# A change to a kernel

A Trainium2 kernel in raw Bass. Each change is traced through the code before it is run; then its result is given, and at the end why.

## The inputs

From the reference program:

~~~python
D_MODEL = 1024
BATCH = 1
SEQ = 512
DEPTH = 2
N_MIXERS = 2
N_RWKV = (DEPTH + N_MIXERS - 1) // N_MIXERS
N_MLA = DEPTH // N_MIXERS
NORM_EPS = 1e-6
RWKV_HEAD = 64
RWKV_HEADS = D_MODEL // RWKV_HEAD
DECAY_LORA = 64
ICLR_LORA = 64
VRES_LORA = 32
GATE_LORA = 160
GN_EPS = 64e-5
MLA_HEADS = 16
QK_NOPE = 64
QK_ROPE = 32
V_HEAD = 64
Q_LORA = 384
KV_LORA = 256
ROPE_THETA = 10000.0
Q_BLOCK = 128
N_EXPERTS = 16
EXPERT_FF = 1024
EC_CAPACITY = 2
kernel_name = 'hybrid_rwkv7_mla_ecmoe_encoder'
~~~

The reference program's inputs, by name, type and shape:

~~~text
x: float32 [1, 512, 1024]
positions: int32 [1, 512]
norm_mix_g: float32 [2, 1024]
norm_ffn_g: float32 [2, 1024]
rw_mu: float32 [1, 6, 1024]
rw_wr: float32 [1, 1024, 1024]
rw_wk: float32 [1, 1024, 1024]
rw_wv: float32 [1, 1024, 1024]
rw_wo: float32 [1, 1024, 1024]
rw_w0: float32 [1, 2, 1024]
rw_w1: float32 [1, 2, 1024, 64]
rw_w2: float32 [1, 2, 64, 1024]
rw_a0: float32 [1, 2, 1024]
rw_a1: float32 [1, 2, 1024, 64]
rw_a2: float32 [1, 2, 64, 1024]
rw_g1: float32 [1, 1024, 160]
rw_g2: float32 [1, 160, 1024]
rw_kk: float32 [1, 1024]
rw_ka: float32 [1, 1024]
rw_rk: float32 [1, 16, 64]
rw_gn_g: float32 [1, 1024]
rw_gn_b: float32 [1, 1024]
rw_v0: float32 [0, 1024]
rw_v1: float32 [0, 1024, 32]
rw_v2: float32 [0, 32, 1024]
mla_w_in: float32 [1, 1024, 672]
mla_q_norm_g: float32 [1, 384]
mla_kv_norm_g: float32 [1, 256]
mla_w_uq: float32 [1, 384, 1536]
mla_w_ukv: float32 [1, 256, 2048]
mla_q_head_g: float32 [1, 96]
mla_k_head_g: float32 [1, 96]
mla_w_o: float32 [1, 1024, 1024]
moe_router: float32 [2, 1024, 16]
moe_w_gate: float32 [2, 16, 1024, 1024]
moe_w_up: float32 [2, 16, 1024, 1024]
moe_w_down: float32 [2, 16, 1024, 1024]
~~~

## The kernel

This version passes the check below. Parts that the changes do not touch are left out, as marked.

~~~python
from contextlib import ExitStack
import numpy as np
import concourse.bass as bass
from concourse import mybir
F32 = mybir.dt.float32
I32 = mybir.dt.int32
ALU = mybir.AluOpType
ACT = mybir.ActivationFunctionType
AX = mybir.AxisListType.X
P = 128
D = 1024
S = 512
NT = S // P
ND = D // P
# ... lines 15 to 33 left out
NE = 16
FF = 1024
CAP = 2 * S // NE
# ... lines 37 to 41 left out
class Jobs:
    def __init__(self, order, count=(0,) * NB):
        self.at, self.count = {}, list(count)
        for name, bank in order:
            self.count[bank] += 1
            self.at[name] = (bank, self.count[bank])
    def __getitem__(self, name):
        return self.at[name]
def trunk(nc, a):
    with ExitStack() as ctx:
        sem = lambda name: ctx.enter_context(nc.semaphore(name))
# ... lines 53 to 63 left out
        def place(start):
            at = [start]
            def take(*shape):
                n = int(np.prod(shape))
                v = arena[:, at[0]:at[0] + n]
                at[0] += n
                assert at[0] <= ARENA, at[0]
# ... lines 71 to 75 left out
            take.at = at
# ... lines 77 to 88 left out
        AFTER_H = common.at[0]
# ... lines 90 to 101 left out
        assert pre.at[0] <= ARENA - (3 * ND * S + 4 * S)
# ... lines 103 to 122 left out
        blocks_at = body.at[0]
        blocks = [[body(2, NT, CH) for _ in range(2)] for _ in range(LEVELS)]
        Um = [body(2, NT, CH) for _ in range(2)]
        inverse_at = body.at[0]
# ... lines 127 to 130 left out
        assert over.at[0] <= body.at[0]
# ... lines 132 to 134 left out
        assert over.at[0] <= blocks_at + LEVELS * 2 * S
# ... lines 136 to 138 left out
        assert body.at[0] <= ARENA - (3 * ND * S + 4 * S), (body.at[0], ARENA - (3 * ND * S + 4 * S))
# ... lines 140 to 150 left out
        rstd4 = tiny(4)
        iota_s = tiny(CAP)
        proj = place(AFTER_H + D)
        wo_sb = proj(ND, D)
        assert proj.at[0] <= RING0
# ... lines 156 to 160 left out
        xeT = moe(ND, 2 * CAP)
        hidT = [moe(ND, CAP) for _ in range(2)]
# ... lines 163 to 167 left out
        pick = moe(NT, 2 * CAP)
        pick_gate = moe(NT, 2 * CAP)
        assert moe.at[0] <= RING0 - CHUNK
        aff = tiny(NT * (NE + 2)).rearrange("p (t e) -> p t e", t=NT)
        slot = tiny(NT * (NE + 2)).rearrange("p (t e) -> p t e", t=NT)
# ... lines 173 to 175 left out
        affT, workT, maskT, cumT = fin(S), fin(S), fin(S), fin(S)
        assert fin.at[0] >= proj.at[0]
        lgT, router_pad, sel, gcol = fin(S), fin(ND, 32), fin(NE), fin(ND)
        top8 = fin(8)
        logit = fin(NT, NE)
        iota_i = fin(CAP).bitcast(I32)
        token_i = fin(NT).bitcast(I32)
        assert fin.at[0] <= RING0 - ND * NE
        router_sb = arena[:, RING0 - ND * NE:RING0].rearrange("p (k n) -> p k n", k=ND)
# ... lines 185 to 190 left out
        assert inp.at[0] <= mla.at[0]
# ... lines 192 to 223 left out
        free = [sem(f"bank_free{b}") for b in range(NB)]
# ... lines 225 to 240 left out
        state_ready = [sem(f"state_ready{d}") for d in range(2)]
        keys_added, corrections_added, parts_added = sem("keys_added"), sem("corrections_added"), sem("parts_added")
        ycen_ready = sem("y_centred")
        ysq_ready = sem("y_squares")
        yvar_ready = sem("y_variance")
        yrstd_ready = sem("y_rstd")
        ynorm_ready = sem("y_normed")
        x_ready = sem("x_ready")
        router_ready = sem("router_ready")
        logit_ready = sem("logit_ready")
        exp_ready = sem("exp_ready")
        aff_ready = sem("aff_ready")
# ... lines 253 to 258 stand in the diff
        crstd_ready = sem("crstd_ready")
        cnorm_ready = sem("cnorm_ready")
        red_ready = sem("angles_reduced")
        trig_ready = sem("trig_ready")
        freq_ready = sem("freq_ready")
        krstd_ready = sem("krstd_ready")
        k_ready = sem("k_ready")
        qksq_ready = sem("qksq_ready")
        qkss_ready = sem("qkss_ready")
        qkrstd_ready = sem("qkrstd_ready")
        qk_ready = sem("qk_ready")
        max_ready = sem("max_ready")
        prob_ready = sem("prob_ready")
        banks = full + free
        norm_sems = banks + [sq_ready, rstd_ready, h_ready]
        inputs_sems = banks + [mix_ready, gate_ready]
        prep_sems = banks + [cols_ready, ksq_ready, knorm_clamped, knorm_root, cum_ready, exps_ready, operands_ready]
# ... lines 276 to 282 stand in the diff
        arrive = sem("arrive")
        arrive_sp = sem("arrive_sp")
        go = {e: sem(f"go_{e}") for e in ("pe", "act", "dve", "sp")}
        ld_x = sem("ld_x")
        ld_x2 = sem("ld_x2")
        ld_gain = [sem(f"ld_gain{n}") for n in range(4)]
        ld_vec = sem("ld_vec")
        ld_lora = sem("ld_lora")
        ld_pair = sem("ld_pair")
        ld_gate = sem("ld_gate")
        y_stored, ld_y = sem("y_stored"), sem("ld_y")
        ld_wo = [sem(f"ld_wo{n}") for n in range(2)]
# ... lines 295 to 307 left out
        ld_rows = [sem(f"ld_rows{n}") for n in range(2)]
        block = ctx.enter_context(nc.Block())
        def meet(eng, name):
            eng.drain().then_inc(arrive_sp if name == "sp" else arrive, 1)
            eng.wait_ge(go[name], 1)
            eng.sem_clear(go[name])
        def meet_pool(pool, used, names=("pe", "act", "dve")):
            pool.drain()
            pool.wait_ge(arrive, 3)
            pool.sem_clear(arrive)
            if "sp" in names:
                pool.wait_ge(arrive_sp, 1)
                pool.sem_clear(arrive_sp)
            numbers = sorted(s.num for s in used)
            while numbers:
                n = 1
                while n < len(numbers) and numbers[n] == numbers[0] + n:
                    n += 1
                pool.sem_clear(range(numbers[0], numbers[0] + n))
                numbers = numbers[n:]
            for n in names:
                pool.sem_inc(go[n], 1)
# ... lines 330 to 338 left out
        def job_read(eng, jobs, name):
            b, n = jobs[name]
            eng.wait_ge(free[b], n)
        norm_jobs = Jobs([(k, k) for k in range(ND)])
# ... lines 343 to 353 left out
        def norm_pool(pool):
# ... lines 355 to 357 left out
            nc.gpsimd.tensor_tensor(rstd4, ssum, mhalf[:, 0:4], ALU.pow).then_inc(rstd_ready, 1)
        def norm_dve(dve, n):
            dve.wait_ge(ld_gain[n], 16)
            dve.wait_ge(rstd_ready, 1)
            for t in range(NT):
                nc.vector.scalar_tensor_tensor(h_tok[:, t, :], x_sb[:, t, :], rstd4[:, t:t + 1], gain_row,
# ... lines 364 to 375 left out
        pre_jobs = Jobs([("cols", 0), ("w", 1), ("a", 2), ("ga", 3), ("gb", 4)])
# ... lines 377 to 430 left out
        half = [slice(n * CH, (n + 1) * CH) for n in range(2)]
# ... lines 432 to 470 left out
        order = []
        for u in range(NPAIR):
            order += [(("LR", 0, h, u), 2 + h) for h in range(2)] + [(("L", h, u), 6 + h) for h in range(2)]
            order += [(("LR", 1, h, u), 4 + h) for h in range(2)]
            order += [(("bonus", u), 6), (("vt", u), 7), (("at0", u), 0), (("bt0", u), 1)]
            order += [(("MR", 0, h, u), 2 + h) for h in range(2)]
            order += [(("kt0", u), 6), (("at1", u), 7), (("bt1", u), 0), (("kt1", u), 1)]
            order += [(("MR", 1, h, u), 4 + h) for h in range(2)]
            more = u < NPAIR - 1
            for piece in FILL[:4] if more else []:
                order += prep_jobs(piece, u)
            order += [(("yT", u), 7)] if u else []
            order += [(("x0", 0, u), 6), (("x0", 1, u), 7)]
            order += prep_jobs(FILL[4], u) if more else []
            for lv in range(LEVELS):
                order += [(("X", lv, d, u), 2 * d) for d in range(2)]
                if lv < LAST:
                    order += [(("T", lv, d, u), 2 * d) for d in range(2)]
                order += [(("U", lv, d, u), {0: (4, 0), LAST: (0, 4)}.get(lv, (4, 5))[d]) for d in range(2)]
            order += [(("PQ", d, h, u), 2 * d + h) for d in range(2) for h in range(2)]
            order += [(("N", d, u), 4 + d) for d in range(2)]
            order += [(("ZM", d, p, u), 2 * d + p) for d in range(2) for p in range(2)]
            order += [(("v", u), 7)] if more else []
            order += [(("g", u), 6), (("y", 0, u), 0), (("y", 1, u), 1)]
        rj = Jobs(order + [(("yT", NPAIR), 7)])
# ... lines 496 to 498 left out
        pj = Jobs(alone + [(("v", 0), 6)])
        def bc(v, *shape):
            return v.to_broadcast(list(shape))
# ... lines 502 to 504 left out
        token = lambda c: slice(c * CH, (c + 1) * CH)
# ... lines 506 to 553 left out
        def prep_cols(dve, pair):
            nc.vector.tensor_copy(pc.unsqueeze(2), cols.rearrange("p (g q) -> p g q", q=ND)[:, :, bass.ds(pair, 1)])
# ... lines 556 to 558 left out
        def prep_dve(dve, piece, jb, u, par):
# ... lines 560 to 599 left out
            if piece[0] == "ops" and 2 in piece[2]:
# ... lines 601 to 605 left out
                nc.vector.tensor_copy(end_dec[par][:, d, :].unsqueeze(2), end)
# ... lines 607 to 630 left out
        def across(pe, kind, st, d, u):
            bs = [open_job(pe, rj, (kind, d, h, u)) for h in range(2)]
            for m in range(NT):
                for p in range(2):
                    c = 2 * m + p
                    last = [nc.tensor.matmul(bs[h][half[p], m * P:(m + 1) * P], st[half[h], token(c)],
# ... lines 637 to 645 left out
        def inverse_step(pe, name, there, lands, st, mv):
            open_job(pe, rj, name)
            v = two_banks(name)
            for m in range(NT):
                for h in range(2):
                    for p in range(2):
                        q = swapped(p, h, there)
                        last = nc.tensor.matmul(v[swapped(p, h, lands), h, token(m)], st(q, h, m), mv(q, h, m), start=True, stop=True)
            last.then_inc(full[rj[name][0]], 1)
        def within(pe, name, w, st, mv):
            b = open_job(pe, rj, name)
            for h in range(2):
                for m in range(NT):
                    for p in range(2):
                        o = (h * NT + m) * w
                        last = nc.tensor.matmul(b[half[p], o:o + w], st(half[p], h, m), mv(half[p], h, m), start=True, stop=True)
            last.then_inc(full[rj[name][0]], 1)
        def pairs_pe(pe):
            for u in range(NPAIR):
# ... lines 665 to 763 left out
                for d in range(2):
                    job_read(pe, rj, ("U", LEVELS - 1, d, u))
                    job_read(pe, rj, ("x0", d, u))
                    job_read(pe, rj, (f"at{d}", u))
# ... lines 768 to 825 left out
                def out_part(mv, st, first):
                    for h in range(2):
                        for m in range(NT):
                            for q in half:
                                last = nc.tensor.matmul(ys[h][q, token(m)], st(q, h, m), mv(q, h, m), start=(first and m == 0),
# ... lines 831 to 955 left out
        def pairs_pool(pool):
            for u in range(NPAIR):
                def take_blocks(lv, d):
                    nc.gpsimd.tensor_tensor(blocks[lv][d].rearrange("p h m j -> p (h m) j"), LRB[d].rearrange("p h m a j -> p (h m) a j")[:, :, 0, :],
                                            bc(level_mask[:, lv, :].unsqueeze(1), P, 2 * NT, CH), ALU.mult).then_inc(blocks_ready, 1)
                for d in range(2):
# ... lines 962 to 965 left out
                    nc.gpsimd.tensor_tensor(Um[d].rearrange("p h m j -> p (h m) j"), blocks[0][d].rearrange("p h m j -> p (h m) j"),
                                            bc(eye.unsqueeze(1), P, 2 * NT, CH), ALU.add).then_inc(blocks_ready, 1)
# ... lines 968 to 973 left out
        def y_centre(dve):
# ... lines 975 to 978 left out
            nc.vector.tensor_tensor(y3, y3, bc(stat.unsqueeze(2), P, 8, HEAD), ALU.subtract).then_inc(ycen_ready, 1)
# ... lines 980 to 982 left out
        def y_scale(dve, n):
            dve.wait_ge(yrstd_ready, n)
            nc.vector.tensor_tensor(ysq.rearrange("p (g v) -> p g v", v=HEAD), y3, bc(rstd8.unsqueeze(2), P, 8, HEAD), ALU.mult).then_inc(ynorm_ready, 1)
# ... lines 986 to 997 left out
        def pairs_dve(dve):
            for u in range(NPAIR):
                more = u < NPAIR - 1
                def masked(kind, d, dst):
                    for h in range(2):
                        name = (kind, d, h, u)
                        b = job_full(dve, rj, name)
                        nc.vector.tensor_tensor(dst[:, h, :, 0:2, :].rearrange("p m a j -> p m (a j)"), b[:, :].rearrange("p (m x) -> p m x", m=NT),
                                                bc(strict_incl[d].rearrange("p a j -> p (a j)").unsqueeze(1), P, NT, P), ALU.mult).then_inc(free[rj[name][0]], 1)
# ... lines 1007 to 1009 left out
                for h in range(2):
                    name = ("L", h, u)
                    b = job_full(dve, rj, name)
                    nc.vector.tensor_tensor(Tm[:, h].rearrange("p d (m j) -> p d m j", j=CH), b[:, :].rearrange("p (d m j) -> p d m j", d=2, j=CH),
                                            bc(lower4.unsqueeze(2), P, 2, NT, CH), ALU.mult).then_inc(free[rj[name][0]], 1)
# ... lines 1015 to 1023 left out
                for lv in range(LEVELS):
                    for d in range(2):
                        name = ("X", lv, d, u)
                        job_full(dve, rj, name)
                        nc.vector.tensor_tensor(Xm[d].rearrange("p (h m) j -> p h m j", h=2), two_banks(name).rearrange("p h (m j) -> p h m j", j=CH),
                                                bc(eye.unsqueeze(1).unsqueeze(1), P, 2, NT, CH), ALU.add).then_inc(free[rj[name][0]], 1)
# ... lines 1030 to 1050 left out
                for d in range(2):
                    for p in range(2):
                        name = ("ZM", d, p, u)
                        b = job_full(dve, rj, name)[:, :].rearrange("p (m a j) -> p m a j", m=NT, a=2)
                        nc.vector.tensor_tensor(ZM[d][:, p, :, 1, :], b[:, :, 1, :], bc(eye.unsqueeze(1), P, NT, CH), ALU.add)
# ... lines 1056 to 1078 left out
        order = []
        for t in range(NT):
            order += [(("out", t, z), (2 * t + z) % 4) for z in range(2)]
            order += [(("tr", t, i), 4 + i) for i in range(2)] + [(("lg", t), 6 + t % 2)]
        order += [("sel", 0), ("at", 1), ("st", 2)]
        ojs = [Jobs(order, rj.count), Jobs(order)]
        tile = lambda t: slice(t * P, (t + 1) * P)
        def out_pe(pe, n):
            oj = ojs[n]
            pe.wait_ge(ld_wo[n], 16)
            def out(t, z, ks=range(ND)):
                b = open_job(pe, oj, ("out", t, z)) if 0 in ks else ps[oj[("out", t, z)][0]]
# ... lines 1091 to 1093 left out
                if ND - 1 in ks:
                    last.then_inc(full[oj[("out", t, z)][0]], 1)
            def turn_x(t):
                pe.wait_ge(x_ready, t + 1)
                for i in range(2):
                    b = open_job(pe, oj, ("tr", t, i))
# ... lines 1100 to 1102 left out
            def logits(t):
                for i in range(2):
                    job_read(pe, oj, ("tr", t, i))
                b = open_job(pe, oj, ("lg", t))
                for k in range(ND):
                    g = slice(k % 4 * 32, k % 4 * 32 + 32)
# ... lines 1109 to 1111 left out
            def select(t):
                job_read(pe, oj, ("lg", t))
                b = open_job(pe, oj, "sel")
                last = nc.tensor.matmul(b[:, t * NE:(t + 1) * NE], lgT[:, tile(t)], sel, start=True, stop=True)
                if t == NT - 1:
                    last.then_inc(full[oj["sel"][0]], 1)
# ... lines 1118 to 1141 left out
            b = open_job(pe, oj, "at")
            for t in range(NT):
                last = nc.tensor.transpose(b[0:NE, tile(t)], aff[:, t, 0:NE], ident[:, :])
            last.then_inc(full[oj["at"][0]], 1)
            pe.wait_ge(slot_ready, 1)
            b = open_job(pe, oj, "st")
            for t in range(NT):
                last = nc.tensor.transpose(b[:, t * NE:(t + 1) * NE], cumT[0:NE, tile(t)], ident[0:NE, 0:NE])
            last.then_inc(full[oj["st"][0]], 1)
        def out_act(act, n):
            oj = ojs[n]
# ... lines 1153 to 1155 left out
            def turned(t):
                b = job_full(act, oj, ("tr", t, 0))
                nc.scalar.copy(hT[:, 0:4, tile(t)], b[:, :].rearrange("p (k s) -> p k s", k=4)).then_inc(free[4], 1)
            def scaled(t):
                act.wait_ge(h_ready, t + 1)
                nc.scalar.activation(h_tok[:, t, :], h_tok[:, t, :], ACT.Copy, scale=rstd4[:, t:t + 1]).then_inc(h_done[n], 1)
            def logits(t):
                b = job_full(act, oj, ("lg", t))
# ... lines 1164 to 1175 left out
        def out_pool(pool, layer):
            pool.wait_ge(ld_router[layer], 16)
            pool.wait_ge(ld_gcol[layer], 16)
            nc.gpsimd.memset(router_pad[:, :, NE:32], 0.0)
            nc.gpsimd.tensor_tensor(router_pad[:, :, 0:NE], router_sb, gcol.unsqueeze(2).to_broadcast([P, ND, NE]), ALU.mult)
            nc.gpsimd.tensor_tensor(sel, ident[:, 0:NE], ident[:, 32:32 + NE], ALU.add)
            for g in (2, 3):
                pool.drain()
                nc.gpsimd.tensor_tensor(sel, sel, ident[:, 32 * g:32 * g + NE], ALU.add)
            pool.drain().then_inc(router_ready, 1)
            pool.wait_ge(ld_gain[2 * layer + 1], 16)
            for t in range(NT):
# ... lines 1188 to 1190 left out
                nc.gpsimd.tensor_tensor(rstd4[:, t:t + 1], ssum[:, t:t + 1], mhalf[:, 0:1], ALU.pow).then_inc(rstd_ready, 1)
                if t == NT - 1:
                    nc.gpsimd.iota(iota_i, [[1, CAP]], base=0, channel_multiplier=0)
                    nc.gpsimd.iota(token_i, [[P, NT]], base=0, channel_multiplier=1)
                    nc.gpsimd.memset(slot[:, :, NE:NE + 2], -1.0)
                    nc.gpsimd.memset(aff[:, :, NE:NE + 2], 0.0)
                    pool.drain().then_inc(iota_ready, 1)
                for h in range(2):
                    o = slice(h * 512, (h + 1) * 512)
# ... lines 1200 to 1202 left out
        def out_dve(dve, n):
            oj = ojs[n]
            if n == 0:
                dve.wait_ge(ld_x2, 16 * NT)
            def added(t, z):
                b = job_full(dve, oj, ("out", t, z))
                xs = x_sb[:, t, z * 512:(z + 1) * 512]
                nc.vector.tensor_tensor(xs, xs, b[:, :], ALU.add).then_inc(free[oj[("out", t, z)][0]], 1)
                if z:
                    dve.drain().then_inc(x_ready, 1)
            def turned(t):
                b = job_full(dve, oj, ("tr", t, 1))
# ... lines 1215 to 1224 left out
            v = a["x"][0].rearrange("(t p) d -> p t d", p=P)
            for t in range(NT):
                sp.dma_start(x_sb[:, t, :], v[:, t, :]).then_inc(s, 16)
        def load_gain(sp, n):
            layer, which = divmod(n, 2)
            g = a[("norm_mix_g", "norm_ffn_g")[which]][layer:layer + 1, :]
            sp.dma_start(gain_row, g.to_broadcast([P, D])).then_inc(ld_gain[n], 16)
        def load_router(sp, layer):
            sp.dma_start(router_sb, a["moe_router"][layer].rearrange("(k p) n -> p k n", p=P)).then_inc(ld_router[layer], 16)
            sp.dma_start(gcol, a["norm_ffn_g"][layer].rearrange("(k p) -> p k", p=P), allow_slow_non_contiguous=True).then_inc(ld_gcol[layer], 16)
        def route_dve(dve, layer):
            oj = ojs[layer]
            dve.wait_ge(rstd_ready, NT)
# ... lines 1238 to 1244 stand in the diff
            nc.vector.tensor_tensor(logit, lg, rmax.unsqueeze(2).to_broadcast([P, NT, NE]), ALU.subtract).then_inc(logit_ready, 1)
            dve.wait_ge(exp_ready, 1)
            nc.vector.tensor_reduce(rsum_t, logit, AX, ALU.add)
            dve.drain()
            nc.vector.reciprocal(rmax, rsum_t)
# ... lines 1250 to 1256 stand in the diff
                dve.drain()
                nc.vector.match_replace(workT[0:NE, :], top8[0:NE, :], workT[0:NE, :], -1.0)
            dve.drain()
            nc.vector.tensor_scalar(maskT[0:NE, :], workT[0:NE, :], 0.0, None, ALU.is_lt)
            dve.drain()
            nc.vector.tensor_tensor_scan(cumT[0:NE, :], maskT[0:NE, :], maskT[0:NE, :], 0.0, ALU.add, ALU.max)
            dve.drain()
            nc.vector.tensor_tensor(cumT[0:NE, :], cumT[0:NE, :], maskT[0:NE, :], ALU.mult)
            dve.drain()
            nc.vector.tensor_scalar(cumT[0:NE, :], cumT[0:NE, :], -1.0, None, ALU.add).then_inc(slot_ready, 1)
            dve.wait_ge(iota_ready, 1)
# ... lines 1268 to 1283 stand in the diff
        for i in range(PAIRS):
            order += [(("rows", i), 2), (("x", i, 0), 0), (("x", i, 1), 1), (("comb", i), 2)]
# ... lines 1286 to 1315 stand in the diff
                    g = i * CPP + c
                    arrived(pe, layer, g)
                    b = open_job(pe, xj, name) if c % 2 == 0 else ps[xj[name][0]]
                    for k in range(4):
                        for z in range(2):
                            last = nc.tensor.matmul(b[z * CAP:(z + 1) * CAP, :], st[:, k, :],
                                                    ring[g % RING][:, k, z * 512:(z + 1) * 512],
                                                    start=(c % 2 == 0 and k == 0), stop=(c % 2 == 1 and k == 3))
                    last.then_inc(full[xj[name][0]] if c % 2 else chunk_used[layer], 1)
                def up_to_hidden(name, e, c):
                    for h in range(2):
                        chunk_into(name, c + h, xeT[:, 4 * h:4 * h + 4, e * CAP:(e + 1) * CAP])
                def down(e, h):
                    chunk_into(("down", i, e), 8 + 2 * e + h, hidT[e][:, 4 * h:4 * h + 4, :])
                def turn_hidden(e):
                    pe.wait_ge(hid_ready, 2 * i + e + 1)
                    b = open_job(pe, xj, ("hid", i, e))
                    for k in range(4):
                        last = nc.tensor.transpose(b[:, k * P:(k + 1) * P], hid[e][:, k * P:(k + 1) * P], ident[:, :])
                    last.then_inc(full[7], 1)
                for z in range(2):
                    job_read(pe, xj, ("x", i, z))
                up_to_hidden(("gate", i, 0), 0, 0)
                up_to_hidden(("up", i, 0), 0, 2)
                up_to_hidden(("gate", i, 1), 1, 4)
# ... lines 1341 to 1347 stand in the diff
                down(0, 1)
                job_read(pe, xj, ("hid", i, 1))
                down(1, 0)
                down(1, 1)
                job_read(pe, xj, ("comb", i))
                if i < PAIRS - 1:
                    gather_pe(pe, i + 1, layer)
                for e in range(2):
                    job_read(pe, xj, ("down", i, e))
                for j in range(8):
                    t, z = divmod(j, 2)
# ... lines 1359 to 1365 stand in the diff
                    nc.scalar.copy(xeT[:, 4 * z:4 * z + 4, :].rearrange("p k s -> p (k s)"), b[:, :]).then_inc(free[z], 1)
                for e in range(2):
                    b = job_full(act, xj, ("gate", i, e))
                    if e:
                        act.wait_ge(hid_ready, 2 * i + 1)
                    nc.scalar.activation(th, b[:, :], ACT.Tanh, scale=0.5).then_inc(tanh_ready, 1)
                for e in range(2):
                    b = job_full(act, xj, ("hid", i, e))
                    nc.scalar.copy(hidT[e].rearrange("p (z k) s -> p k z s", z=2),
                                   b[:, :].rearrange("p (k z s) -> p k z s", k=4, z=2)).then_inc(free[7], 1)
                for e in range(2):
                    b = job_full(act, xj, ("down", i, e))
                    for z in range(2):
# ... lines 1379 to 1391 stand in the diff
            rows(0)
            for i in range(PAIRS):
                b = job_full(dve, xj, ("comb", i))
                nc.vector.tensor_copy(combT, b[:, :]).then_inc(free[2], 1)
                for e in range(2):
                    dve.wait_ge(tanh_ready, 2 * i + e + 1)
                    nc.vector.scalar_tensor_tensor(th, th, 1.0, ps[3][:, :], ALU.add, ALU.mult).then_inc(free[3], 1)
                    dve.drain()
                    b = job_full(dve, xj, ("up", i, e))
                    nc.vector.scalar_tensor_tensor(hid[e].rearrange("p (k q) -> p q k", k=4), th.rearrange("p (q k) -> p q k", k=4), 0.5,
                                                   b[:, :].rearrange("p (q k) -> p q k", k=4), ALU.mult, ALU.mult).then_inc(free[4], 1)
# ... lines 1403 to 1409 stand in the diff
                    t, z = divmod(j, 2)
                    b = job_full(dve, xj, ("add", i, j))
                    xs = x_sb[:, t, z * 512:(z + 1) * 512]
                    nc.vector.tensor_tensor(xs, xs, b[:, :], ALU.add).then_inc(free[COMB[j]], 1)
        def load_chunk(sp, layer, g):
            i, c = divmod(g, CPP)
            e, r = divmod(c, 4) if c < 8 else ((c - 8) // 2, 4 + c % 2)
            w, h = (("moe_w_gate", 0), ("moe_w_gate", 1), ("moe_w_up", 0), ("moe_w_up", 1), ("moe_w_down", 0), ("moe_w_down", 1))[r]
# ... lines 1418 to 1423 stand in the diff
                sp.wait_ge(full[xj[name][0]], xj[name][1])
            else:
                sp.wait_ge(chunk_used[layer], i * (CPP // 2) + c // 2 + 1)
        def load_experts(sp, layer):
            if layer == 0:
                sp.wait_ge(ydone_ready, NPAIR)
            for g in range(3):
                load_chunk(sp, layer, g)
            rows = h_dram.rearrange("(t p) d -> p t d", p=P)
            for t in range(NT):
                if t == NT - 1:
                    if layer == 0:
                        job_full(sp, ojs[0], ("out", NT - 1, 1))
                    load_chunk(sp, layer, 3)
                    load_chunk(sp, layer, 4)
                sp.wait_ge(h_done[layer], t + 1)
                sp.dma_start(rows[:, t, :], h_tok[:, t, :]).then_inc(h_stored[layer], 16)
            load_chunk(sp, layer, 5)
            load_chunk(sp, layer, 6)
            sp.wait_ge(hT_read[layer], 1)
# ... lines 1444 to 1452 stand in the diff
                load_chunk(sp, layer, g)
        CB = [(t, z) for t in range(NT) for z in range(2)]
        NC = (QL + KVL) // P
        mj = Jobs([(x, n) for n, x in enumerate(CB)] + [("cols", 0)] + [(("cT", j), j + 1) for j in range(NC)])
        def mla_in_pe(pe):
            pe.wait_ge(ld_win, 16)
            for t, z in CB:
                w = 512 if z == 0 else QL + KVL + ROPE - 512
                b = open_job(pe, mj, (t, z))
                for k in range(ND):
                    last = nc.tensor.matmul(b[:, 0:w], hT[:, k, t * P:(t + 1) * P], win_sb[:, k, z * 512:z * 512 + w],
                                            start=(k == 0), stop=(k == ND - 1))
# ... lines 1465 to 1503 left out
        def mla_in_dve(dve):
# ... lines 1505 to 1508 left out
            nc.vector.tensor_tensor(red, pos_f.unsqueeze(2).to_broadcast([P, NT, HALF]), freq.unsqueeze(1).to_broadcast([P, NT, HALF]), ALU.mult)
# ... lines 1510 to 1542 left out
            nc.vector.tensor_tensor(k_rope, raw, head_gain[:, 1, NOPE:].unsqueeze(1).to_broadcast([P, NT, ROPE]), ALU.mult)
# ... lines 1544 to 1549 left out
        def number(names):
            return Jobs([(x, n % NB) for n, x in enumerate(names)])
# ... lines 1552 to 1597 left out
        def keys_sum_dve(dve, u):
# ... lines 1599 to 1601 left out
            nc.vector.tensor_tensor(kss.rearrange("p (t h) -> p t h", h=2), kss.rearrange("p (t h) -> p t h", h=2),
                                    krope_ss.unsqueeze(2).to_broadcast([P, NT, 2]), ALU.add).then_inc(qkss_ready, 1)
        def keys_scale_dve(dve, jobs, u):
            job_read(dve, jobs, ("kv", u, 1))
            dve.wait_ge(krstd_ready, u + 1)
            nc.vector.tensor_tensor(k_tok[:, :, 0:NOPE], k_tok[:, :, 0:NOPE], krstd.unsqueeze(2).to_broadcast([P, 8, NOPE]), ALU.mult)
            for h in range(2):
                nc.vector.tensor_tensor(k_tok[:, :, NOPE:].rearrange("p (t h) c -> p t h c", h=2)[:, :, h, :], k_rope,
                                        krstd.rearrange("p (t h) -> p t h", h=2)[:, :, h:h + 1].to_broadcast([P, NT, ROPE]), ALU.mult)
# ... lines 1611 to 1623 left out
        def queries_dve(dve, jobs, u):
# ... lines 1625 to 1628 left out
            nc.vector.tensor_tensor(x, x, head_gain[:, 0, NOPE:].unsqueeze(1).to_broadcast([P, 8, ROPE]), ALU.mult)
# ... lines 1630 to 1779 left out
        def _(pool):
# ... lines 1781 to 1785 left out
            everyone = ("pe", "act", "dve", "sp")
            meet_pool(pool, [])
            norm_pool(pool)
            meet_pool(pool, norm_sems)
            meet_pool(pool, inputs_sems, everyone)
            masks_pool(pool)
            meet_pool(pool, [consts_ready])
            meet_pool(pool, prep_sems, everyone)
            pairs_pool(pool)
            y_rstd(pool, NPAIR)
            for layer in range(2):
                if layer == 1:
                    norm_pool(pool)
                    meet_pool(pool, norm_sems)
                    mla_in_pool(pool)
                    meet_pool(pool, mla_in_sems, everyone)
                    attn_first_pool(pool)
                    meet_pool(pool, heads_sems, everyone)
# ... lines 1804 to 1816 stand in the diff
            norm_pe(pe)
            meet(pe, "pe")
            pre_pe(pe)
            meet(pe, "pe")
            meet(pe, "pe")
            first_pe(pe)
            meet(pe, "pe")
            pairs_pe(pe)
            for layer in range(2):
                if layer == 1:
                    norm_pe(pe)
                    meet(pe, "pe")
                    mla_in_pe(pe)
                    meet(pe, "pe")
                    attn_first_pe(pe)
                    meet(pe, "pe")
# ... lines 1833 to 1839 stand in the diff
        @block.scalar
        def _(act):
            meet(act, "act")
            norm_act(act, True)
            meet(act, "act")
            pre_act(act)
            meet(act, "act")
            meet(act, "act")
            first_act(act)
            meet(act, "act")
            pairs_act(act)
            last_y_act(act)
            for layer in range(2):
                if layer == 1:
                    norm_act(act, False)
                    meet(act, "act")
                    mla_in_act(act)
                    meet(act, "act")
                    attn_first_act(act)
                    meet(act, "act")
# ... lines 1860 to 1867 stand in the diff
        def _(dve):
            meet(dve, "dve")
            norm_dve(dve, 0)
            meet(dve, "dve")
            pre_dve(dve)
            meet(dve, "dve")
            masks_dve(dve)
            meet(dve, "dve")
            first_dve(dve)
            meet(dve, "dve")
            pairs_dve(dve)
            last_y_dve(dve)
            for layer in range(2):
                if layer == 1:
                    norm_dve(dve, 2)
                    meet(dve, "dve")
                    mla_in_dve(dve)
                    meet(dve, "dve")
                    attn_first_dve(dve)
                    meet(dve, "dve")
# ... lines 1888 to 1896 stand in the diff
        def _(sp):
            load_x(sp, ld_x)
            load_gain(sp, 0)
            for dst, w, swap in ((w1_sb, "rw_w1", 0), (a1_sb, "rw_a1", 1)):
                for e in range(2):
                    sp.dma_start(dst[:, :, half[e ^ swap]], a[w][0, e].rearrange("(k p) n -> p k n", p=P)).then_inc(ld_lora, 16)
            for lo, hi in ((0, GATE // 2), (GATE // 2, GATE)):
                sp.dma_start(g1_sb[:, :, lo:hi], a["rw_g1"][0].rearrange("(k p) n -> p k n", p=P)[:, :, lo:hi]).then_inc(ld_lora, 16)
            rows = [(V_MU, a["rw_mu"][0].rearrange("g (k p) -> (g k) p", p=P), 6), (V_KK, a["rw_kk"][0].rearrange("(k p) -> k p", p=P), 1),
                    (V_KA, a["rw_ka"][0].rearrange("(k p) -> k p", p=P), 1), (V_W0, a["rw_w0"][0].rearrange("g (k p) -> (g k) p", p=P), 2),
                    (V_A0, a["rw_a0"][0].rearrange("g (k p) -> (g k) p", p=P), 2), (V_GNG, a["rw_gn_g"][0].rearrange("(k p) -> k p", p=P), 1),
                    (V_GNB, a["rw_gn_b"][0].rearrange("(k p) -> k p", p=P), 1), (V_RK, a["rw_rk"][0].rearrange("(k u) j -> k (u j)", u=2), 1)]
            for at, src, n in rows:
                sp.dma_start(vec_rows[at * ND:(at + n) * ND, :], src).then_inc(ld_vec, 16)
# ... lines 1911 to 1942 left out
            sp.dma_start(head_gain[:, 0, :], a["mla_q_head_g"][0:1, :].to_broadcast([P, QK])).then_inc(ld_mla, 16)
            sp.dma_start(head_gain[:, 1, :], a["mla_k_head_g"][0:1, :].to_broadcast([P, QK])).then_inc(ld_mla, 16)
# ... lines 1945 to 1947 left out
            attn_loads(sp, 0)
            meet(sp, "sp")
            sp.dma_start(wo_sb, wo[1]).then_inc(ld_wo[1], 16)
            load_gain(sp, 3)
            meet(sp, "sp")
            attn_loads(sp, 1)
            for u in range(NPAIR - 2):
                sp.wait_ge(full[aj[("q", u, 1)][0]], aj[("q", u, 1)][1])
                attn_loads(sp, u + 2)
            meet(sp, "sp")
            sp.wait_ge(ld_pair2, 32 * NPAIR)
            load_router(sp, 1)
# ... lines 1960 to 1966 stand in the diff
        'rw_w2', 'rw_a0', 'rw_a1', 'rw_a2', 'rw_g1', 'rw_g2', 'rw_kk', 'rw_ka', 'rw_rk', 'rw_gn_g', 'rw_gn_b',
        'mla_w_in', 'mla_q_norm_g', 'mla_kv_norm_g', 'mla_w_uq', 'mla_w_ukv', 'mla_q_head_g', 'mla_k_head_g',
        'mla_w_o', 'moe_router', 'moe_w_gate', 'moe_w_up', 'moe_w_down']
def kernel(**inputs):
    import concourse.bacc as bacc
    from concourse.bass_utils import run_bass_kernel_spmd
    nc = bacc.Bacc("TRN2", target_bir_lowering=False, num_devices=1)
    arrays, args = {}, {}
    for name in _INS:
        arrays[f"in_{name}"] = np.ascontiguousarray(inputs[name])
        args[name] = nc.dram_tensor(f"in_{name}", arrays[f"in_{name}"].shape, mybir.dt.from_np(arrays[f"in_{name}"].dtype),
                                    kind="ExternalInput").ap()
# ... lines 1979 to 1982 left out
~~~

## The check

Each version is built for the chip and then run in the instruction-level simulator with its race detector on. The run must end, and the outputs must be finite and agree with the reference within bounds. A version can fail by a data race, a semaphore race, a deadlock, NaN or inf, wrong values, a read of memory that it has not written, or a refusal by the build. The simulator fills memory that was never written with NaN and refuses most reads of bytes that still belong to an earlier tile.

## Change 1, to the kernel above

~~~diff
--- before.py
+++ after.py
@@ -253,6 +253,7 @@
         slot_ready = sem("slot_ready")
         iota_ready = sem("iota_ready")
         pick_ready = sem("pick_ready")
+        gate_picked = sem("gate_picked")
         tanh_ready = sem("tanh_ready")
         hid_ready = sem("hid_ready")
         css_ready = sem("css_ready")
@@ -276,7 +277,7 @@
         y_sems = [ycen_ready, ysq_ready, yvar_ready, yrstd_ready, ynorm_ready, ydone_ready]
         pairs_sems = prep_sems + y_sems + [blocks_ready, keys_added, corrections_added, parts_added] + chain_ready + state_ready
         route_sems = banks + [sq_ready, rstd_ready, h_ready, x_ready, router_ready, logit_ready, exp_ready, aff_ready, slot_ready, iota_ready]
-        moe_sems = banks + [pick_ready, tanh_ready, hid_ready]
+        moe_sems = banks + [gate_picked, pick_ready, tanh_ready, hid_ready]
         mla_in_sems = banks + [css_ready, crstd_ready, cnorm_ready, red_ready, trig_ready, freq_ready]
         heads_sems = banks + [ksq_ready, qkss_ready, krstd_ready, k_ready, qksq_ready, qkrstd_ready, qk_ready]
         attn_sems = heads_sems + [max_ready, prob_ready]
@@ -1238,7 +1239,7 @@
             b = job_full(dve, oj, "sel")
             dve.sem_inc(hT_read[layer], 1)
             lg = logit
-            nc.vector.tensor_tensor(lg, b[:, 0:NT * NE].rearrange("p (t e) -> p t e", t=NT), rstd4.unsqueeze(2).to_broadcast([P, NT, NE]), ALU.mult)
+            nc.vector.tensor_tensor(lg, b[:, 0:NT * NE].rearrange("p (t e) -> p t e", t=NT), rstd4.unsqueeze(2).to_broadcast([P, NT, NE]), ALU.mult).then_inc(free[oj["sel"][0]], 1)
             dve.drain()
             nc.vector.tensor_reduce(rmax, lg, AX, ALU.max)
             dve.drain()
@@ -1250,7 +1251,7 @@
             dve.drain()
             nc.vector.tensor_tensor(aff[:, :, 0:NE], logit, rmax.unsqueeze(2).to_broadcast([P, NT, NE]), ALU.mult).then_inc(aff_ready, 1)
             b = job_full(dve, oj, "at")
-            nc.vector.tensor_copy(workT[0:NE, :], b[0:NE, :])
+            nc.vector.tensor_copy(workT[0:NE, :], b[0:NE, :]).then_inc(free[oj["at"][0]], 1)
             for n in range(CAP // 8):
                 dve.drain()
                 nc.vector.max(top8[0:NE, :], workT[0:NE, :])
@@ -1268,16 +1269,20 @@
             nc.vector.tensor_copy(iota_s, iota_i)
             nc.vector.tensor_copy(token_f, token_i)
             b = job_full(dve, oj, "st")
-            nc.vector.tensor_copy(slot[:, :, 0:NE], b[:, 0:NT * NE].rearrange("p (t e) -> p t e", t=NT))
+            nc.vector.tensor_copy(slot[:, :, 0:NE], b[:, 0:NT * NE].rearrange("p (t e) -> p t e", t=NT)).then_inc(free[oj["st"][0]], 1)
             dve.drain().then_inc(routed[layer], 1)
             picks(dve, 0)
         def picks(dve, first):
-            for t in range(NT):
-                for e in range(2):
-                    o = slice(e * CAP, (e + 1) * CAP)
-                    at = slot[:, t, first + e:first + e + 1]
-                    nc.vector.tensor_scalar(pick[:, t, o], iota_s, at, None, ALU.is_equal)
-                    nc.vector.tensor_scalar(pick_gate[:, t, o], iota_s, at, aff[:, t, first + e:first + e + 1], ALU.is_equal, ALU.mult)
+            for gated in range(2):
+                for t in range(NT):
+                    for e in range(2):
+                        o = slice(e * CAP, (e + 1) * CAP)
+                        at = slot[:, t, first + e:first + e + 1]
+                        if gated:
+                            nc.vector.tensor_scalar(pick_gate[:, t, o], iota_s, at, aff[:, t, first + e:first + e + 1], ALU.is_equal, ALU.mult)
+                        else:
+                            nc.vector.tensor_scalar(pick[:, t, o], iota_s, at, None, ALU.is_equal)
+                dve.drain().then_inc(gate_picked if gated else pick_ready, 1)
         PAIRS = NE // 2
         COMB = [7, 5, 6, 7, 5, 6, 7, 5]
         order = []
@@ -1286,30 +1291,34 @@
             for e in range(2):
                 order += [(("gate", i, e), 3), (("up", i, e), 4), (("hid", i, e), 7), (("down", i, e), 5 + e)]
             order += [(("add", i, j), COMB[j]) for j in range(8)]
-        xj = Jobs(order)
+        xjs = [Jobs(order, oj.count) for oj in ojs]
         h_dram = a["out"][0]
         def arrived(pe, layer, g):
             s = g % RING
             pe.wait_ge(ld_chunk[s], (g // RING + 1 + len(range(s, CPP * PAIRS, RING)) * layer) * 16)
-        def rows_pe(pe, i):
+        def rows_pe(pe, i, layer):
+            xj = xjs[layer]
             pe.wait_ge(pick_ready, i + 1)
             b = open_job(pe, xj, ("rows", i))
             for t in range(NT):
                 last = nc.tensor.matmul(b[:, 0:1], pick[:, t, :], token_f[:, t:t + 1], start=(t == 0), stop=(t == NT - 1))
             last.then_inc(full[2], 1)
         def gather_pe(pe, i, layer):
+            xj = xjs[layer]
             pe.wait_ge(ld_rows[layer], 16 * (i + 1))
             for z in range(2):
                 b = open_job(pe, xj, ("x", i, z))
                 for k in range(4):
                     last = nc.tensor.transpose(b[:, k * P:(k + 1) * P], xe_tok[:, (4 * z + k) * P:(4 * z + k + 1) * P], ident[:, :])
                 last.then_inc(full[z], 1)
+            pe.wait_ge(gate_picked, i + 1)
             b = open_job(pe, xj, ("comb", i))
             for t in range(NT):
                 last = nc.tensor.transpose(b[:, t * P:(t + 1) * P], pick_gate[:, t, :], ident[:, :])
             last.then_inc(full[2], 1)
         def moe_pe(pe, layer):
-            rows_pe(pe, 0)
+            xj = xjs[layer]
+            rows_pe(pe, 0, layer)
             gather_pe(pe, 0, layer)
             for i in range(PAIRS):
                 def chunk_into(name, c, st):
@@ -1341,7 +1350,7 @@
                 turn_hidden(0)
                 up_to_hidden(("up", i, 1), 1, 6)
                 if i < PAIRS - 1:
-                    rows_pe(pe, i + 1)
+                    rows_pe(pe, i + 1, layer)
                 job_read(pe, xj, ("hid", i, 0))
                 down(0, 0)
                 turn_hidden(1)
@@ -1359,7 +1368,8 @@
                     b = open_job(pe, xj, ("add", i, j))
                     nc.tensor.matmul(b[:, :], combT[:, t * P:(t + 1) * P], ye[:, z * 512:(z + 1) * 512],
                                      start=True, stop=True).then_inc(full[COMB[j]], 1)
-        def moe_act(act):
+        def moe_act(act, layer):
+            xj = xjs[layer]
             for i in range(PAIRS):
                 for z in range(2):
                     b = job_full(act, xj, ("x", i, z))
@@ -1379,13 +1389,15 @@
                         nc.scalar.copy(ye[e * CAP:(e + 1) * CAP, z * 512:(z + 1) * 512], b[z * CAP:(z + 1) * CAP, :])
                     act.drain().then_inc(free[5 + e], 1)
         def moe_pool(pool, layer):
+            xj = xjs[layer]
             pool.wait_ge(h_stored[layer], 16 * NT)
             for i in range(PAIRS):
                 job_read(pool, xj, ("rows", i))
                 if i:
                     job_full(pool, xj, ("x", i - 1, 1))
                 nc.gpsimd.indirect_dma_start(xe_tok, None, h_dram, bass.IndirectOffsetOnAxis(ap=row_index, axis=0)).then_inc(ld_rows[layer], 16)
-        def moe_dve(dve):
+        def moe_dve(dve, layer):
+            xj = xjs[layer]
             def rows(i):
                 b = job_full(dve, xj, ("rows", i))
                 nc.vector.tensor_copy(row_index, b[:, 0:1]).then_inc(free[2], 1)
@@ -1403,7 +1415,6 @@
                     dve.drain().then_inc(hid_ready, 1)
                     if e == 0 and i < PAIRS - 1:
                         picks(dve, 2 * i + 2)
-                        dve.drain().then_inc(pick_ready, 1)
                 if i < PAIRS - 1:
                     rows(i + 1)
                 for j in range(8):
@@ -1418,6 +1429,7 @@
             src = a[w][layer][2 * i + e, h * 512:(h + 1) * 512, :].rearrange("(p k) n -> p k n", k=4)
             sp.dma_start(ring[g % RING], src).then_inc(ld_chunk[g % RING], 16)
         def chunk_read(sp, layer, g):
+            xj = xjs[layer]
             i, c = divmod(g, CPP)
             if c % 2:
                 name = (("gate", i, 0), ("up", i, 0), ("gate", i, 1), ("up", i, 1), ("down", i, 0), ("down", i, 1))[c // 2]
@@ -1444,9 +1456,8 @@
             load_chunk(sp, layer, KEPT)
             sp.wait_ge(h_stored[layer], 16 * NT)
             load_chunk(sp, layer, KEPT + 1)
-            if layer == 0:
-                meet(sp, "sp")
             sp.wait_ge(routed[layer], 1)
+            sp.wait_ge(ld_rows[layer], 16)
             load_chunk(sp, layer, KEPT + 2)
             for g in range(RING, CPP * PAIRS):
                 chunk_read(sp, layer, g - RING)
@@ -1804,13 +1815,9 @@
                     attn_pool(pool)
                     meet_pool(pool, attn_sems, everyone)
                 out_pool(pool, layer)
-                if layer == 0:
-                    meet_pool(pool, route_sems + [x for x in pairs_sems if x not in banks], everyone)
-                else:
-                    meet_pool(pool, route_sems)
                 moe_pool(pool, layer)
                 if layer == 0:
-                    meet_pool(pool, moe_sems, everyone)
+                    meet_pool(pool, moe_sems + [x for x in route_sems + pairs_sems if x not in banks], everyone)
         @block.tensor
         def _(pe):
             meet(pe, "pe")
@@ -1833,7 +1840,6 @@
                     attn_pe(pe)
                     meet(pe, "pe")
                 out_pe(pe, layer)
-                meet(pe, "pe")
                 moe_pe(pe, layer)
                 if layer == 0:
                     meet(pe, "pe")
@@ -1860,8 +1866,7 @@
                     attn_act(act)
                     meet(act, "act")
                 out_act(act, layer)
-                meet(act, "act")
-                moe_act(act)
+                moe_act(act, layer)
                 if layer == 0:
                     meet(act, "act")
         @block.vector
@@ -1888,9 +1893,7 @@
                     attn_dve(dve)
                     meet(dve, "dve")
                 out_dve(dve, layer)
-                meet(dve, "dve")
-                dve.sem_inc(pick_ready, 1)
-                moe_dve(dve)
+                moe_dve(dve, layer)
                 if layer == 0:
                     meet(dve, "dve")
         @block.sync
@@ -1960,7 +1963,7 @@
             load_experts(sp, 1)
             o = a["out"][0].rearrange("(t p) d -> p t d", p=P)
             for t in range(NT):
-                job_read(sp, xj, ("add", PAIRS - 1, 2 * t + 1))
+                job_read(sp, xjs[1], ("add", PAIRS - 1, 2 * t + 1))
                 sp.dma_start(o[:, t, :], x_sb[:, t, :]).then_inc(stored, 16)
             sp.wait_ge(stored, 16 * NT)
 _INS = ['x', 'positions', 'norm_mix_g', 'norm_ffn_g', 'rw_mu', 'rw_wr', 'rw_wk', 'rw_wv', 'rw_wo', 'rw_w0', 'rw_w1',
~~~

### Trace

1. The hunks, in order.
 - A new semaphore `gate_picked` is made, and it joins `moe_sems`.
 - `route_dve`: the readers of `sel` (bank 0), `at` (bank 1) and `st` (bank 2) now increment `free`.
 - `picks`: all `pick` writes, drain, `pick_ready`; then all `pick_gate` writes, drain, `gate_picked`.
 - `xj` becomes `xjs`, one numbering per layer, continuing `oj.count`. `rows_pe`, `gather_pe`, `moe_pe`, `moe_act`, `moe_pool`, `moe_dve`, `chunk_read` and the final SP waits select from it.
 - `gather_pe` waits for `gate_picked` before `comb`.
 - `moe_dve` loses its trailing `pick_ready` drain.
 - `load_experts`: the layer 0 meet goes, and a wait on `ld_rows[layer] >= 16` precedes chunk `KEPT + 2`.
 - The meeting between routing and experts goes on all engines. Its clears move to the layer 0 expert meeting.

2. Numbering. Does every count continue correctly without the clear? `ojs[0]` starts at `rj.count` and `ojs[1]` at zero, since layer 1 follows `meet_pool(pool, attn_sems, everyone)`, whose list holds `banks`. `Jobs.__init__` copies with `list(count)`, so the two `xjs` do not alter `oj.count`. With C the layer 0 count of bank 0 before `out`, `out` (0,0) and (2,0) take C+1 and C+2, `sel` C+3, and `("x",0,0)` C+4. In layer 1 these are 1, 2, 3, 4. Both follow the semaphore values.

3. Are any `free` increments missing at the handover? The body of `open_job` is left out; its use implies a wait for the bank's previous job to be read.
 - Bank 0: `added` increments for `out`, and the new `lg` multiply for `sel`.
 - Bank 1: `at` gets its increment from the `workT` copy.
 - Bank 2: `st` gets its increment from the `slot` copy, before `("rows",0)` opens.
 - Bank 3: its last `out` is read by `added`.
 - Banks 4 and 5: `logits` waits by `job_read` for both `tr` jobs, the last trip t=3 included.
 - Banks 6 and 7: `select` waits for `lg`.
 Every count is filled, and no bank opens for the experts short by one.

4. Could different incrementers meet one wait? `free[0]` is raised by DVE for `sel`, then by ACT for `("x",0,0)`. ACT waits for `full[0]`, which PE raises only after opening the bank past `sel`. `free[7]` passes from ACT (`lg`, `hid`) to DVE (`add`) with the same open and full steps between. `full` is raised by PE only, in program order. SP's layer 0 wait for `("out", NT-1, 1)` on `full[3]` comes before SP's fourth h store, which the gather and so the first `gate` need, so it cannot see values from `gate`. The order holds.

5. Pick signals. `route_dve` ends with `picks(dve, 0)`: `pick_ready` = 1, `gate_picked` = 1. `rows_pe(0)` waits for 1, and `comb` 0 for 1. In trip i=0, at e=0, both become 2; `rows_pe(1)` waits for 2 and `gather_pe(1)` for 2. In trip i=3 both become 5, as pair 4 asks. In trip i=6 both become 8, which pair 7 needs. At i=7 neither `picks` nor a next `rows_pe` exists. The old explicit `dve.sem_inc(pick_ready, 1)` is replaced by the drain in `picks`, so there is no double count.

6. Do the later picks overwrite operands in use? Before `picks(dve, 2*i+2)`, DVE has passed `job_full` for `("comb", i)`. PE issues that last transpose after the `rows` matmuls, and the Trainium skill's TensorE page states that matmuls start and complete in program order. So `pick` and `pick_gate` of pair i have both been read. On the other side, PE reads `pick` after a DVE drain and `pick_gate` after a second one. `iota_s`, `token_f` and `slot` are written before the `routed` drain, hence before `pick_ready`.

7. The removed meeting also separated aliased arena regions. Which expert writes can now run early?
 - DVE writes `row_index` after `full[2]` of `rows`. PE gets there only after `pick_ready`, so `lgT`, `cumT`, `logit`, `workT` and the router operands are finished: `st` has been read and DVE has drained.
 - Pool writes `xe_tok` after `h_stored[layer] >= 16 * NT` and after `row_index` is released through `free[2]`. Each store follows `h_done`, so Pool's and ACT's work on the normalised tokens is done too.
 - ACT writes `xeT` after `full[z]` of `x`, which follows `ld_rows`. `combT`, `th`, `hid` and `hidT` come later in that chain.
 Even a region under `h_tok` or `hT` is covered for these. `row_index` is the one written before `h_stored` is known to be reached; its place is in left-out lines. The printed code shows no overlap.

8. SP and the ring. The load of `KEPT + 2` formerly followed the meeting in layer 0 and only `routed` in layer 1. Does the new wait cover what the meeting covered? `ld_rows >= 16` means that the first gather landed, which implies h stores, row read, `pick_ready` and routing. The gather is the only DMA in flight on `ld_rows[layer]` then: the second waits for `full` of `("x", 0, 1)`, itself after PE's wait for 16. The Trainium skill's DMA page warns of two DMAs sharing a semaphore; that case does not arise.

9. Can the new SP wait close a cycle? The gather needs four h stores, all issued earlier by SP, and `free[2]` from DVE. DVE needs `rows` from PE, which needs no ring chunk. `gather_pe(0)` also needs none. SP is therefore released before PE uses chunks beyond those already issued. After that, `chunk_read(g - RING)` uses the shifted `full` counts or `chunk_used[layer]`, whose scheme is unchanged. No cycle.

10. Meetings. Pool, PE, ACT and DVE each lose one per layer. SP loses one in layer 0 only, where the removed Pool meeting was `everyone`; the removed layer 1 meeting had no SP. The remaining counts match for `arrive` 3 and `arrive_sp` 1. SP's layer 0 expert meeting lies in left-out lines and is not changed.

11. The combined clear. `numbers` would stumble on duplicates. `moe_sems` holds banks, `gate_picked`, `pick_ready`, `tanh_ready` and `hid_ready`; the rest is `route_sems + pairs_sems` without banks. The printed lists share no name across routing and pairs. `rstd_ready`, `h_ready`, `x_ready` and `aff_ready` are cleared before layer 1 reuses them. `ydone_ready` is awaited by SP at the start of `load_experts`, before its meeting. Layer 1 ends without another clear, which nothing later needs.

12. Builder limits. One semaphore is added against the skill's 256 per core; the total cannot be formed from the printed lines. The moved `tensor_scalar` instructions keep their operands, and no memory is added.

13. Weighing. The riskiest new access is the early expert work over routing buffers. It is closed by `pe.wait_ge(pick_ready, i + 1)` together with `pool.wait_ge(h_stored[layer], 16 * NT)`. Bank continuity is closed by the three new `free` increments. What remains is unseen placement of `row_index` and the semaphore total. The forecast is a pass.

Verdict before the run: it passes the check (chance of passing: 88 in 100).

### Result

The version passed the check. It also gave the right result on a Trainium2 chip.

## Why change 1 passed

A near version deadlocked:

~~~text
DeadlockException: Deadlock detected!
simulate(): machine quiescent with 27 timeline(s) still parked — deadlock:
  Core 0: PE waits for ACT, ACT waits for PE.
  Core 0: PE is stuck at I-9278 (Matmult, kernel.py:1304): bank_free2 
~~~

From that version to this one:

~~~diff
--- before.py
+++ after.py
@@ -1240,5 +1240,5 @@
             dve.sem_inc(hT_read[layer], 1)
             lg = logit
-            nc.vector.tensor_tensor(lg, b[:, 0:NT * NE].rearrange("p (t e) -> p t e", t=NT), rstd4.unsqueeze(2).to_broadcast([P, NT, NE]), ALU.mult)
+            nc.vector.tensor_tensor(lg, b[:, 0:NT * NE].rearrange("p (t e) -> p t e", t=NT), rstd4.unsqueeze(2).to_broadcast([P, NT, NE]), ALU.mult).then_inc(free[oj["sel"][0]], 1)
             dve.drain()
             nc.vector.tensor_reduce(rmax, lg, AX, ALU.max)
@@ -1252,5 +1252,5 @@
             nc.vector.tensor_tensor(aff[:, :, 0:NE], logit, rmax.unsqueeze(2).to_broadcast([P, NT, NE]), ALU.mult).then_inc(aff_ready, 1)
             b = job_full(dve, oj, "at")
-            nc.vector.tensor_copy(workT[0:NE, :], b[0:NE, :])
+            nc.vector.tensor_copy(workT[0:NE, :], b[0:NE, :]).then_inc(free[oj["at"][0]], 1)
             for n in range(CAP // 8):
                 dve.drain()
@@ -1270,5 +1270,5 @@
             nc.vector.tensor_copy(token_f, token_i)
             b = job_full(dve, oj, "st")
-            nc.vector.tensor_copy(slot[:, :, 0:NE], b[:, 0:NT * NE].rearrange("p (t e) -> p t e", t=NT))
+            nc.vector.tensor_copy(slot[:, :, 0:NE], b[:, 0:NT * NE].rearrange("p (t e) -> p t e", t=NT)).then_inc(free[oj["st"][0]], 1)
             dve.drain().then_inc(routed[layer], 1)
             picks(dve, 0)
@@ -1458,4 +1458,5 @@
             load_chunk(sp, layer, KEPT + 1)
             sp.wait_ge(routed[layer], 1)
+            sp.wait_ge(ld_rows[layer], 16)
             load_chunk(sp, layer, KEPT + 2)
             for g in range(RING, CPP * PAIRS):
~~~

The place most easily broken is bank 2 at the handover. The rule comes from the code: `Jobs(order, oj.count)` continues the routing numbers. If `open_job`, whose body is not printed, waits for the bank's earlier jobs, each routing job must also raise `free` once. For `("rows", 0)` that includes `st`, and the line that supplies it is the `slot` copy with `.then_inc(free[oj["st"][0]], 1)`. `sel` on bank 0 and `at` on bank 1 get theirs likewise, ahead of `("x", 0, 0)` and `("x", 0, 1)`.

The near version lacks all three increments. Its message stops PE at a Matmult on `bank_free2`. That is likely the first `rows` matmul of layer 0: it is the first bank 2 job after `st`, and PE issues it before either `x` transpose. The message names ACT as the partner. ACT likely waits for `x` from PE, while the missing bank 2 increment belongs to DVE's copy in the printed code.

In the kernel before the change, the meeting cleared the bank semaphores and `Jobs(order)` restarted at zero, so the three reads needed no increment.

The added `ld_rows` wait replaces the meeting SP lost in layer 0; the near version lacks it too, but its message reports only the deadlock, so what fails without this wait alone is not shown.

The trace in hindsight. The forecast was right. Step 3 decided it: `st`, `at` and `sel` are released by the three new increments; step 2's numbers recount correctly (C+1, C+2, C+3, C+4, and 1 to 4 in layer 1). Step 5's counts 1, 2, 5 and 8 also hold.

Step 11 is false in "`numbers` would stumble on duplicates". For 5, 5, 6 the loop clears 5 and then 5 to 6: one redundant clear. The printed lists contain no duplicate either way.

Step 3 on `open_job` and on some bank 5 to 7 increments, step 7 on placement, step 10 on SP's meeting and step 12 on the semaphore total rested on left-out lines. The pass and the correct chip result settle the semaphore total, and show no harm from placement in those runs.

To carry over. When a meeting that cleared bank semaphores is removed and job numbers run on, check that every last reader before it, on each bank, now raises `free` exactly once.
